# A change to a kernel

A Trainium2 kernel in Tile. Each change is traced through the code before it is run; then its result is given, and at the end why.

## The inputs

From the reference program:

~~~python
D_MODEL = 1024
BATCH = 1
SEQ = 2048
DEPTH = 1
HEAD_DIM = 64
N_HEADS_A = 8
N_KV_A = 2
GROUP_A = N_HEADS_A // N_KV_A
WINDOW_A = 128
N_HEADS_B = 8
DILATED_PATTERNS = ((128, 1), (512, 4), (2048, 16))
WIDTH_A = N_HEADS_A * HEAD_DIM
WIDTH_B = N_HEADS_B * HEAD_DIM
D_MIX = WIDTH_A + WIDTH_B
KV_WIDTH_A = N_KV_A * HEAD_DIM
D_IN_PROJ = WIDTH_A + 2 * KV_WIDTH_A + 3 * WIDTH_B
N_BIAS_HEADS = N_HEADS_A + N_HEADS_B
NUM_BUCKETS = 32
MAX_DISTANCE = 1024
D_FF = 4 * D_MODEL
PLE_DIM = 256
EPS = 1e-6
NEG = -1e30
kernel_name = "hybrid_wingqa_dilated_sandwich_layer"
_drawn_inputs = setup_inputs
def setup_inputs(seed: int = 0) -> dict:
    key = jax.random.key(seed)
    ks = jax.random.split(key, 20)
    nrm = lambda k, shape, scale: (jax.random.normal(k, shape, jnp.float32) * scale)
    gain = lambda k, n: 1.0 + nrm(k, (DEPTH, n), 0.02)
    return {
        "x": nrm(ks[0], (BATCH, SEQ, D_MODEL), 1.0),
        "p": nrm(ks[1], (DEPTH, BATCH, SEQ, PLE_DIM), 1.0),
        "rel_bias_table": nrm(ks[2], (NUM_BUCKETS, N_BIAS_HEADS), 0.5),
        "g_pre_mix": gain(ks[3], D_MODEL),
        "w_in": nrm(ks[4], (DEPTH, D_MODEL, D_IN_PROJ), D_MODEL ** -0.5),
        "sink_a": nrm(ks[5], (DEPTH, N_HEADS_A), 0.5),
        "g_out_a": gain(ks[6], WIDTH_A),
        "g_out_b": gain(ks[7], WIDTH_B),
        "w_o": nrm(ks[8], (DEPTH, D_MIX, D_MODEL), D_MIX ** -0.5),
        "g_post_mix": gain(ks[9], D_MODEL),
        "g_pre_mlp": gain(ks[10], D_MODEL),
        "w_up": nrm(ks[11], (DEPTH, D_MODEL, D_FF), D_MODEL ** -0.5),
        "w_down": nrm(ks[12], (DEPTH, D_FF, D_MODEL), D_FF ** -0.5),
        "g_post_mlp": gain(ks[13], D_MODEL),
        "w_ple_proj": nrm(ks[14], (DEPTH, PLE_DIM, D_MODEL), PLE_DIM ** -0.5),
        "w_ple_gate": nrm(ks[15], (DEPTH, D_MODEL, D_MODEL), D_MODEL ** -0.5),
        "b_ple_gate": nrm(ks[16], (DEPTH, D_MODEL), 0.02),
        "g_post_ple": gain(ks[17], D_MODEL),
    }
def setup_inputs(seed=0):
    import zlib
    import numpy as np
    out = dict(_drawn_inputs(seed))
    spreads = {}
    factors = {'sink_a': 8.0,
     'g_out_a': 21.637,
     'g_out_b': 22.469,
     'g_post_mix': 11.269,
     'g_pre_mlp': 15.962,
     'g_post_mlp': 18.641,
     'b_ple_gate': 29.97,
     'g_post_ple': 25.605}
    for name, (base, spread) in spreads.items():
        noise = np.random.default_rng([zlib.crc32(name.encode()), seed]).standard_normal(out[name].shape)
        drawn = base * np.exp(spread * noise) if base else spread * noise
        out[name] = __import__('jax').numpy.asarray(drawn.astype(out[name].dtype))
    for name, factor in factors.items():
        out[name] = (out[name] * factor).astype(out[name].dtype)
    return out
~~~

## The kernel

This version passes the check below. Parts that the changes do not touch are left out, as marked.

~~~python
import itertools
import math
from contextlib import ExitStack
import numpy as np
import concourse.bacc as _bacc
import concourse.bass as bass
import concourse.tile as tile
from concourse import mybir
from concourse.bass_utils import run_bass_kernel_spmd
F32 = mybir.dt.float32
F32R = mybir.dt.float32r
AF = mybir.ActivationFunctionType
ALU = mybir.AluOpType
PSUM = bass.MemoryType.PSUM
DRAM = bass.MemoryType.DRAM
D = 1024
S = 2048
DH = 64
NH = 8
R = 16
NA = 128
DIN = 2304
DFF = 4096
PLE = 256
EPS = 1e-6
BIG = 1e30
NR = 512
NREP = 36
PATTERNS = (1, 4, 16)
VA0, VA1 = 640, 768
def _bucket(rel):
    half, max_exact = 16, 8
    n = np.abs(rel)
    nf = np.maximum(n, 1).astype(np.float32)
    large = max_exact + (
        np.log(nf / np.float32(max_exact)) / np.float32(math.log(1024 / max_exact))
        * np.float32(half - max_exact)
    ).astype(np.int32)
    large = np.minimum(large, half - 1)
    return np.where(rel > 0, half, 0) + np.where(n < max_exact, n, large)
def _constants():
    rel = np.arange(NR) - 255
    onehot = np.zeros((32, 4, NR), np.float32)
    mask = np.zeros((16, 4, NR), np.float32)
    for i, (dil, half) in enumerate(((1, 128), (1, 64), (4, 64), (16, 64))):
        b = _bucket(rel * dil)
        onehot[b, i, np.arange(NR)] = 1.0
        mask[:, i, :] = np.where(np.abs(rel) <= half, 0.0, BIG)[None]
    return onehot, mask, np.repeat(np.eye(32, dtype=np.float32), 64, axis=1)
def layer(ctx, tc, a, out):
    nc = tc.nc
    pe, act, dve, pool, sp = nc.tensor, nc.scalar, nc.vector, nc.gpsimd, nc.sync
# ... lines 53 to 61 left out
    def bcast(ap2, n):
        return bass.AP(tensor=ap2.tensor, offset=ap2.offset, ap=[[0, 128], [1, n]])
    dram = ctx.enter_context(tc.tile_pool(name="dram", bufs=1, space=DRAM))
    cst = ctx.enter_context(tc.tile_pool(name="cst", bufs=1, reuse_waits="tile"))
    sml = ctx.enter_context(tc.tile_pool(name="sml", bufs=6, reuse_waits="tile"))
    qkd = [dram.tile([128, S], F32, name=f"qkd{i}") for i in range(13)]
    vad = dram.tile([S, 128], F32, name="vad")
    vb3 = dram.tile([16, 128, 512], F32, name="vb3")
    vb1a = dram.tile([4, 128, 512], F32, name="vb1a")
    vb1o = dram.tile([15, 128, 512], F32, name="vb1o")
    vb2a = dram.tile([16, 128, 512], F32, name="vb2a")
    vb2o = dram.tile([12, 128, 512], F32, name="vb2o")
    oad = dram.tile([512, S], F32, name="oad")
    obd = [dram.tile([384, 512], F32, name=f"obd{i}") for i in range(4)]
    mad = dram.tile([S, D], F32, name="mad")
    hd = dram.tile([S, D], F32, name="hd")
    br = dram.tile([4, 8, NR], F32, name="br")
    skew = [dram.tile([8, NREP, NR], F32, name=f"sk{i}") for i in range(4)]
    vsp = dram.tile([2, 128, 8, 512], F32, name="vsp")
    pled = dram.tile([S, D], F32, name="pled")
    ident = cst.tile([128, 128], F32, name="ident")
    sp.dma_start(ident, a["ident"])
    nhalf = cst.tile([128, 1], F32, name="nhalf")
    pool.memset(nhalf, -0.5)
    ones = cst.tile([128, 1], F32, name="ones")
    pool.memset(ones, 1.0)
    gains = {}
    def load_gain(n, *srcs):
        gains[n] = cst.tile([128, 8], F32, name=n + "_t")
        w = 8 // len(srcs)
        for i, src in enumerate(srcs):
            sp.dma_start(gains[n][:, w * i : w * i + w], src.rearrange("o (k p) -> p (o k)", p=128))
    def row_ap(v, off, ap):
        return bass.AP(tensor=v.tensor, offset=v.offset + off, ap=ap)
    def rstd_of(ms):
        v = sml.tile([128, 1], F32, name="var", tag="var")
        dve.tensor_scalar_add(v, ms, EPS)
        r = sml.tile([128, 1], F32, name="rstd", tag="rstd")
        pool.tensor_tensor(r, v, nhalf, op=ALU.pow)
        return r
    def rms(src, junk):
        ms = sml.tile([128, 1], F32, name="ms", tag="ms")
        act.activation(junk, src, AF.Square, scale=1.0 / 32.0, accum_out=ms)
        return rstd_of(ms)
    def split(src, hi, lo):
        act.activation(hi, src, AF.Copy)
        dve.tensor_sub(lo, src, hi.bitcast(F32))
    def split_scaled(src, hi, lo, g):
        act.activation(hi, src, AF.Copy, scale=g)
        dve.scalar_tensor_tensor(lo, src, g, hi.bitcast(F32), op0=ALU.mult, op1=ALU.subtract)
    def mm3(ps, n, lh, ll, rh, rl):
        for k in range(n):
            pe.matmul(ps, lh(k), rh(k), start=k == 0, stop=False)
            pe.matmul(ps, lh(k), rl(k), start=False, stop=False)
            pe.matmul(ps, ll(k), rh(k), start=False, stop=k == n - 1)
    def transpose_tile(src, nk, hi, lo, pst, tag):
        for k0 in range(0, nk, 4):
            n = min(4, nk - k0)
            ps = pst.tile([128, 4, 128], F32, name=tag, tag=tag)
            for k in range(n):
                pe.transpose(ps[:, k, :], src[:, 128 * (k0 + k) : 128 * (k0 + k) + 128], ident)
            split(ps[:, 0:n, :], hi[:, k0 : k0 + n], lo[:, k0 : k0 + n])
    flip = [0, 2]
    def evac(dst, src):
        flip[0] = (flip[0] + 1) % flip[1]
        if flip[0] == 0:
            act.activation(dst, src, AF.Copy)
        else:
            dve.tensor_copy(dst, src)
    def run_items(items, lag2=2, lag3=3):
        for t in range(len(items) + lag3):
            for lag, stage_ in ((0, 0), (lag2, 1), (lag3, 2)):
                if 0 <= t - lag < len(items):
                    items[t - lag][stage_]()
    chunk_of = {}
    for c0 in list(range(0, 640, 128)) + list(range(768, 1792, 128)):
        chunk_of[c0] = len(chunk_of)
    load_gain("pre_mix", a["g_pre_mix"])
    def mm3_pieces(ps, n, lh, ll, rh, rl, per=2):
        for k in range(n):
            pe.matmul(ps, lh(k), rh(k), start=k == 0, stop=False)
            pe.matmul(ps, lh(k), rl(k), start=False, stop=False)
            pe.matmul(ps, ll(k), rh(k), start=False, stop=k == n - 1)
            if k % per == per - 1:
                yield
    def run(gen):
        for _ in gen:
            pass
    stage = ExitStack()
    ox = stage.enter_context(tc.tile_pool(name="ox", bufs=1, side="right", reuse_waits="tile"))
    sg = stage.enter_context(tc.tile_pool(name="sg", bufs=2, side="right", reuse_waits="tile"))
    raws = stage.enter_context(tc.tile_pool(name="raws", bufs=2, side="right", reuse_waits="tile"))
    wcp = stage.enter_context(tc.tile_pool(name="wcp", bufs=2, side="right", reuse_waits="tile"))
    u23 = ExitStack()
    up23 = u23.enter_context(tc.tile_pool(name="up23", bufs=1, side="right", reuse_waits="tile"))
    u01 = ExitStack()
    up01 = u01.enter_context(tc.tile_pool(name="up01", bufs=1, reuse_waits="tile"))
    u = []
    for tb in range(4):
        p_ = up01 if tb < 2 else up23
        u.append((p_.tile([128, 8, 512], F32R, name=f"uhi{tb}"), p_.tile([128, 8, 512], F32R, name=f"ulo{tb}")))
    def load_raw(c):
        raw = raws.tile([128, 8, 128], F32, name="wraw", tag="wraw")
        sp.dma_start(raw, w_in[:, :, c : c + 128])
        return raw
    def split_chunk(w, raw, ks):
        for k in ks:
            split_scaled(raw[:, k], w[:, 0, k], w[:, 1, k], gains["pre_mix"][:, k : k + 1])
    def load_chunk(pl, c):
        w = pl.tile([128, 2, 8, 128], F32R, name="wc", tag="wc")
        split_chunk(w, load_raw(c), range(8))
        return w
    def proj_chunk(w, c, tb, psm, pst, tag):
        uh, ul = u[tb]
        ps = psm.tile([128, 512], F32, name="psm", tag="psm")
        yield from mm3_pieces(ps, 8, lambda k: w[:, 0, k], lambda k: w[:, 1, k], lambda k: uh[:, k], lambda k: ul[:, k])
        t = sg.tile([128, 512], F32, name="sgt", tag="sgt")
        if c == VA0:
            evac(t, ps)
            pt = pst.tile([128, 4, 128], F32, name=tag, tag=tag)
            for j in range(4):
                pe.transpose(pt[:, j, :], t[:, 128 * j : 128 * j + 128], ident)
            t = sg.tile([128, 512], F32, name="sgt", tag="sgt")
            evac(t, pt.rearrange("p j n -> p (j n)"))
            act.dma_start(vad[512 * tb : 512 * tb + 512, :].rearrange("(j a) n -> a j n", j=4),
                         t.rearrange("a (j n) -> a j n", j=4))
            return
        if c < 512 or 768 <= c < 1280:
            act.activation(t, ps, AF.Copy, scale=-0.125)
        else:
            act.activation(t, ps, AF.Copy)
        act.dma_start(qkd[chunk_of[c]][:, 512 * tb : 512 * tb + 512], t)
    def store_v(t, r):
        b4, c4 = r // 4, r % 4
        row, chunk = 512, 128 * 512
        act.dma_start(vb3[r], t)
        act.dma_start(row_ap(vb1o, 8 * r * row, [[chunk, 15], [row, 8], [1, 512]]), t[4:124])
        for i, p0 in ((0, 0), (2, 112)):
            act.dma_start(row_ap(vb1a, i * chunk + 8 * r * row, [[chunk, 2], [row, 8], [1, 512]]), t[p0 : p0 + 16])
        act.dma_start(row_ap(vb2a, 4 * c4 * chunk + 32 * b4 * row, [[chunk, 4], [row, 32], [1, 512]]), t)
        act.dma_start(row_ap(vb2o, 3 * c4 * chunk + 32 * b4 * row, [[chunk, 3], [row, 32], [1, 512]]), t[16:112])
    def natural(dst, src, half, eng):
        eng(dst.rearrange("p (a r) -> p a r", r=R)[:, :, 8 * half : 8 * half + 8], src.rearrange("p (r a) -> p a r", r=8))
    def a_half(q, pair, half):
        raw = raws.tile([128, S // 2], F32, name="wraw", tag="wraw")
        sp.dma_start(raw, qkd[pair][:, half * S // 2 : (half + 1) * S // 2])
        return lambda: natural(q, raw, half, pool.tensor_copy)
    with ExitStack() as st:
        pst = st.enter_context(tc.tile_pool(name="pst", bufs=3, space=PSUM, reuse_waits="tile"))
        psm = st.enter_context(tc.tile_pool(name="psm", bufs=5, space=PSUM, reuse_waits="tile"))
        with ExitStack() as st1:
            w1 = st1.enter_context(tc.tile_pool(name="w1", bufs=2, side="right", reuse_waits="tile"))
            xp = st1.enter_context(tc.tile_pool(name="xp", bufs=3, side="right", reuse_waits="tile"))
            def prep_tile(tb, j):
                xt = xp.tile([128, D], F32, name="xt", tag="xt")
                sp.dma_start(xt, x_v[4 * tb + j])
                xn = xp.tile([128, D], F32, name="xn", tag="xn", bufs=2)
                r = rms(xt, xn)
                pool.tensor_scalar(xn, xt, r, 1.0, op0=ALU.mult, op1=ALU.mult)
                ts_ = slice(128 * j, 128 * j + 128)
                transpose_tile(xn, 8, u[tb][0][:, :, ts_], u[tb][1][:, :, ts_], pst, "pst")
# ... lines 223 to 235 left out
        with ExitStack() as st1:
            tp = st1.enter_context(tc.tile_pool(name="tp", bufs=1, side="right", reuse_waits="tile"))
            tab = tp.tile([32, 16], F32, name="tab")
            sp.dma_start(tab, a["rel_bias_table"])
            oh = tp.tile([32, 4, NR], F32, name="oh")
            sp.dma_start(oh, a["onehot"])
            mk = tp.tile([16, 4, NR], F32, name="mk")
            sp.dma_start(mk, a["mask"])
            for c in (256, 384):
                w = load_chunk(wcp, c)
                for tb in range(4):
                    run(proj_chunk(w, c, tb, psm, pst, "pst"))
                    if c == 256:
                        ps = pst.tile([16, NR], F32, name="bps", tag="pst")
# ... lines 250 to 254 left out
        with ExitStack() as st1:
            wvp = st1.enter_context(tc.tile_pool(name="wvp", bufs=1, side="right", reuse_waits="tile"))
            wv = wvp.tile([128, 2, 8, 512], F32R, name="wv")
            for k in range(8):
                if k % 2 == 0:
                    raw = raws.tile([128, 2, 512], F32, name="wraw", tag="wraw")
                    sp.dma_start(raw, w_in[:, k : k + 2, 1792:2304])
                split_scaled(raw[:, k % 2], wv[:, 0, k], wv[:, 1, k], gains["pre_mix"][:, k : k + 1])
            for r in range(16):
                uh, ul = u[r // 4]
                ts_ = slice(128 * (r % 4), 128 * (r % 4) + 128)
                ps = psm.tile([128, 512], F32, name="psm", tag="psm")
                mm3(ps, 8, lambda k: uh[:, k, ts_], lambda k: ul[:, k, ts_], lambda k: wv[:, 0, k], lambda k: wv[:, 1, k])
                t = sg.tile([128, 512], F32, name="sgt", tag="sgt")
                act.activation(t, ps, AF.Copy)
                store_v(t, r)
        att_a = ExitStack()
        qp = att_a.enter_context(tc.tile_pool(name="qp", bufs=2, side="right", reuse_waits="tile"))
        kp = att_a.enter_context(tc.tile_pool(name="kp", bufs=1, side="right", reuse_waits="tile"))
        kts = []
        for o in (0, 1):
            kt = kp.tile([128, S], F32, name=f"kt{o}")
            if o == 0:
                sp.dma_start(kt, qkd[4])
            else:
                sp.dma_start(kt[0:64], qkd[4][64:128])
                sp.dma_start(kt[64:128], qkd[4][0:64])
            kts.append(kt)
        q_next = qp.tile([128, S], F32, name="q", tag="q")
        for half in range(2):
            a_half(q_next, 0, half)()
        for c in [c for p in range(4) for c in (768 + 128 * p, 1280 + 128 * p)]:
# ... lines 287 to 289 left out
            for tb in range(2):
# ... lines 291 to 293 left out
    psm = att_ps.enter_context(tc.tile_pool(name="psm", bufs=2, space=PSUM, reuse_waits="tile"))
    ps_o = att_ps.enter_context(tc.tile_pool(name="ps_o", bufs=1, space=PSUM, reuse_waits="tile"))
    ps_t = att_ps.enter_context(tc.tile_pool(name="ps_t", bufs=2, space=PSUM, reuse_waits="tile"))
    ps_s = att_ps.enter_context(tc.tile_pool(name="ps_s", bufs=3, space=PSUM, reuse_waits="tile"))
    ordered = att_ps.enter_context(ExitStack())
    ordered.enter_context(tc.manual_schedule(engines=set(ORDERED)))
    HH = [slice(0, 64), slice(64, 128)]
    attb = ExitStack()
    bpre = attb.enter_context(tc.tile_pool(name="bpre", bufs=1, reuse_waits="tile"))
    vps = {2: bpre}
    kps = [bpre, None]
    def load_q(pair):
        q = bpre.tile([128, S], F32, name="bq", tag="bq")
        sp.dma_start(q, qkd[5 + pair])
        return q
    def load_k(pair):
        k = kps[pair % 2].tile([128, S], F32, name="bk", tag="bk")
        sp.dma_start(k, qkd[9 + pair])
        return k
    def load_v(pair, p):
        cols = slice(128 * pair, 128 * pair + 128)
        srcs = ((vb1a, vb1o), (vb2a, vb2o), (vb3,))[p]
        v = vps[p].tile([128, (19, 28, 16)[p], 128], F32, name=f"v{p}", tag=f"v{p}")
        n = 0
        for src in srcs:
            sp.dma_start(v[:, n : n + src.shape[0]], src[:, :, cols].rearrange("c p n -> p c n"))
            n += src.shape[0]
        return v
    def load_b3(pair):
        bs = []
        for hh in range(2):
            b = bpre.tile([128, 128], F32, name="b3", tag=f"b3{hh}")
            sp.dma_start(b, row_ap(skew[3], (2 * pair + hh) * NREP * NR + 255, [[NR - 8, 16], [NR - 1, 8], [1, 128]]))
            bs.append(b)
        return bs
    def load_text(i, h):
        text = raws.tile([128, 384], F32, name="text", tag="wraw")
        sp.dma_start(text, row_ap(skew[i], h * NREP * NR + 127, [[NR - 8, 16], [NR - 1, 8], [1, 384]]))
        return text
    clock, todo = [0], {}
    def later(dt, fn):
        todo.setdefault(clock[0] + dt, []).append(fn)
    def tick():
        while clock[0] in todo:
            for fn in todo.pop(clock[0]):
                fn()
        clock[0] += 1
    class Pipe:
        def __init__(self, between):
            self.items, self.t, self.between = [], 0, between
        def step(self):
            for stage_, lag in ((0, 0), (3, 3), (2, 2), (1, 0)):
                if 0 <= self.t - lag < len(self.items):
                    self.items[self.t - lag][stage_]()
            self.between(self.t)
            tick()
            self.t += 1
        def push(self, items):
            for item in items:
                self.items.append(item)
                self.step()
        def drain(self):
            for _ in range(3):
                self.step()
    st_b = {}
    with ExitStack() as st:
        ap2 = st.enter_context(tc.tile_pool(name="ap2", bufs=1, reuse_waits="tile"))
        ep = st.enter_context(tc.tile_pool(name="ep", bufs=4, reuse_waits="tile"))
        pp = st.enter_context(tc.tile_pool(name="pp", bufs=4, reuse_waits="tile"))
        bp = st.enter_context(tc.tile_pool(name="bp", bufs=2, reuse_waits="tile"))
        nsink = ap2.tile([128, 8], F32, name="nsink")
        sp.dma_start(nsink, bcast(a["sink_a"], 8))
        dve.tensor_scalar_mul(nsink, nsink, -1.0)
        va = ap2.tile([128, 16, 128], F32, name="va")
        def bias_a(b, h):
            text = load_text(0, h)
            return lambda: pool.tensor_copy(b.rearrange("p (k r a) -> p k r a", k=3, r=R),
                                            text.rearrange("p (k a r) -> p k r a", k=3, r=R))
        def new_bias():
            return [bp.tile([128, 384], F32, name="bt", tag=f"bt{hh}") for hh in range(2)]
# ... lines 374 to 376 left out
        def prefetch_a(pair):
            q, b = qp.tile([128, S], F32, name="q", tag="q"), new_bias()
            st_a["next"] = (q, b)
            starts = [lambda: a_half(q, pair, 0), lambda: a_half(q, pair, 1), lambda: bias_a(b[0], 2 * pair),
                      lambda: bias_a(b[1], 2 * pair + 1)]
            for i, start in enumerate(starts):
                later(2 * i, lambda start=start: later(2, start()))
        for kb in range(16):
            sp.dma_start(va[:, kb, :], row_ap(vad, 8 * kb * 128, [[128 * 128, 16], [128, 8], [1, 128]]))
        def normalise():
            e, dn, off = st_a["rd"].pop(0)
            rd = sml.tile([128, 2], F32, name="rd", tag="rd")
            dve.reciprocal(rd, dn)
            for hh in range(2):
                pool.tensor_scalar(e[:, hh, off:384], e[:, hh, off:384], rd[:, hh : hh + 1], 1.0,
                                   op0=ALU.mult, op1=ALU.mult)
        def a_item(pair, n):
# ... lines 394 to 400 left out
            def scores():
                if n == 0:
                    st_a["q"], st_a["b"] = st_a["next"]
                if n == 3 and pair < 3:
                    prefetch_a(pair + 1)
                box.update(q=st_a["q"], b=st_a["b"])
                ps = box["ps"] = [ps_s.tile([128, 512], F32, name="ps_s", tag="ps_s") for _ in range(2)]
                for hh in range(2):
                    kk = kts[(hh + g) % 2].rearrange("p (r a) -> p r a", r=R)[HH[hh], :, 8 * lo_b : 8 * hi_b + 8]
                    pe.matmul(ps[hh][:, 0:w], box["q"][HH[hh], 128 * n : 128 * n + 128],
                              kk.rearrange("p r (k a) -> p k r a", a=8), start=True, stop=True)
            def probs():
                if st_a["rd"]:
                    normalise()
                e = box["e"] = ep.tile([128, 2, 392], F32, name="e", tag="e")
                pool.tensor_copy(e[:, :, 384], nsink[:, 2 * pair : 2 * pair + 2])
                dn = sml.tile([128, 2], F32, name="dn", tag="dn")
                for hh in range(2):
                    tm = sml.tile([128, 1], F32, name="tm", tag="tm")
# ... lines 420 to 426 left out
            def turn():
                box["et"] = []
                for hh in range(2):
                    pt = ps_t.tile([128, 4, 128], F32, name="pt", tag="pt")
                    for kb in range(nb):
                        pe.transpose(pt[:, kb, :], box["e"][:, hh, off + 128 * kb : off + 128 * kb + 128], ident)
                    et = pp.tile([128, 3, 128], F32, name="et", tag="et")
                    if hh:
                        act.activation(et[:, 0:nb], pt[:, 0:nb], AF.Copy)
                    else:
                        dve.tensor_copy(et[:, 0:nb], pt[:, 0:nb])
                    box["et"].append(et)
            def values():
                if n % 4 == 0:
                    st_a["po"] = ps_o.tile([128, 512], F32, name="po", tag="po")
                if n == 0:
                    st_a["o"] = ap2.tile([128, S], F32, name="oc", tag="oc")
# ... lines 444 to 456 left out
        def rest_of_qk():
            cs = [c for p in range(4) for c in (768 + 128 * p, 1280 + 128 * p)]
            w = w_next
            for i, c in enumerate(cs):
                nxt = raw = None
                for n, tb in enumerate((2, 3)):
                    for m, _ in enumerate(proj_chunk(w, c, tb, psm, ps_t, "pt")):
                        if i < 7 and n == 0 and m == 0:
                            raw = load_raw(cs[i + 1])
                            nxt = wcp.tile([128, 2, 8, 128], F32R, name="wc", tag="wc")
                        if i < 7 and 4 * n + m >= 3:
                            j = 4 * n + m - 3
                            split_chunk(nxt, raw, range(2 * j, min(2 * j + 2, 8)))
                        yield
                w = nxt
# ... lines 472 to 474 left out
        def feed(t):
            if t == 57:
                st_b["q"] = load_q(0)
                st_b["k"] = {0: load_k(0)}
                st_b["v"] = {(0, 2): load_v(0, 2)}
                st_b["b"] = {(0, 2): load_b3(0)}
            next(fill, None)
# ... lines 482 to 490 left out
    def load_o(pl, opl, otag, pst, tag, src, t, last=None):
        o = opl.tile([128, 4, 128], F32, name="o", tag=otag)
        n = 4 if last is None else 3
        sp.dma_start(o[:, 0:n], src[:, 128 * t : 128 * t + 128].rearrange("(c p) s -> p c s", p=128))
        def halves():
            oh_ = pl.tile([128, 4, 128], F32R, name="oh_", tag="oh_")
            ol_ = pl.tile([128, 4, 128], F32R, name="ol_", tag="ol_")
            split(o[:, 0:n], oh_[:, 0:n], ol_[:, 0:n])
            act.activation(o[:, 0:n], o[:, 0:n], AF.Square)
            if last is not None:
                split(last, oh_[:, 3], ol_[:, 3])
                act.activation(o[:, 3], last, AF.Square)
            pool.tensor_tensor(o[:, 0:2], o[:, 0:2], o[:, 2:4], op=ALU.add)
            pool.tensor_tensor(o[:, 0], o[:, 0], o[:, 1], op=ALU.add)
            return oh_, ol_
        def norm():
            ps = pst.tile([128, 1], F32, name="pss", tag=tag)
            pe.matmul(ps, o[:, 0], ones, start=True, stop=True)
            ms = sml.tile([128, 1], F32, name="mso", tag="mso")
            dve.tensor_scalar(ms, ps, 1.0 / 512.0, EPS, op0=ALU.mult, op1=ALU.add)
            ro = sml.tile([128, 1], F32, name="ro", tag="ro")
            pool.tensor_tensor(ro, ms, nhalf, op=ALU.pow)
            return ro
        return halves, norm
    def load_wo_k(pl, tag, bufs, kk):
        raw = raws.tile([128, 1024], F32, name="wraw", tag="wraw")
        sp.dma_start(raw, w_o[:, kk, :])
        def halves():
            w = pl.tile([128, 2, 8, 128], F32R, name="wo", tag=tag, bufs=bufs).rearrange("p t k n -> p t (k n)")
            split_scaled(raw, w[:, 0], w[:, 1], gains["out"][:, kk : kk + 1])
            return w[:, 0], w[:, 1]
        return halves
    def load_wo(grp, to):
        def part(k):
            if k < 4:
                halves = load_wo_k(*((wcp, "wc", 2) if k < 2 else (wop, f"wo{k}", 1)), 4 * grp + k)
                later(2, lambda: (to.append(halves()), part(k + 1)))
        part(0)
    A1 = [0, 8, 112, 120] + [8 * c - 4 for c in range(1, 16)]
    wopx = ExitStack()
    wop = wopx.enter_context(tc.tile_pool(name="wop", bufs=2, side="right", reuse_waits="tile"))
    om = ox.tile([128, S], F32, name="om")
    with ExitStack() as st:
        bm = st.enter_context(tc.tile_pool(name="bm", bufs=1, reuse_waits="tile"))
        ep = st.enter_context(tc.tile_pool(name="ep", bufs=3, reuse_waits="tile"))
        pp = st.enter_context(tc.tile_pool(name="pp", bufs=2, reuse_waits="tile"))
        bp = st.enter_context(tc.tile_pool(name="bp", bufs=1, reuse_waits="tile"))
        xp = st.enter_context(tc.tile_pool(name="xp", bufs=1, side="right", reuse_waits="tile"))
        kps[1] = vps[0] = vps[1] = bm
        ops_ = bm.tile([128, 4, S], F32, name="ops")
        def op_of(pair, p):
            return (1, 2, 0 if pair % 2 == 0 else 3)[p]
        def load_bias(pair, i):
            bs = []
            def copies(text, b):
                for v in range(3):
                    src = text[:, 64 * v : 64 * v + 256]
                    if i == 1:
                        pool.tensor_copy(b[:, v].rearrange("p (k r a) -> p k r a", k=2, r=R),
                                         src.rearrange("p (k a r) -> p k r a", k=2, r=R))
                    else:
                        pool.tensor_copy(b[:, v].rearrange("p (k b a) -> p k b a", k=2, b=4),
                                         src.rearrange("p (k a b) -> p k b a", k=2, b=4))
            def part(hh):
                text, b = load_text(i, 2 * pair + hh), bs[hh]
                later(2, lambda: copies(text, b))
            for hh in range(2):
                bs.append(bp.tile([128, 3, 256], F32, name=f"b{i}", tag=f"b{i}{hh}"))
                later(hh, lambda hh=hh: part(hh))
            return bs
        def views(t, p):
            if p == 0:
                return t.rearrange("p (r a) -> p r a", r=R)
            return t.rearrange("p (b c a) -> p b c a", b=4, c=4)
        mixers = []
        sel = xp.tile([32, S], F32R, name="sel")
        def load_sel():
            def part(hf):
                raw = raws.tile([32, S // 2], F32, name="sraw", tag="wraw")
                sp.dma_start(raw, a["sel"][:, hf * S // 2 : (hf + 1) * S // 2])
                later(2, lambda: act.activation(sel[:, hf * S // 2 : (hf + 1) * S // 2], raw, AF.Copy))
            part(0)
            part(1)
        def b_item(pair, p, bank, half):
# ... lines 575 to 579 left out
            def place(j):
                q, qn, kk, v = box["q"], box["qn"], box["k"], box["vt"]
                if p == 0:
# ... lines 583 to 585 left out
                    return (qn[:, 128 * n : 128 * n + 128],
                            views(kk, 0)[:, :, a0 : a0 + 16].rearrange("p r (k a) -> p k r a", k=2), var,
                            [v[:, A1.index(a0 + 8 * c)] for c in range(2)])
                if p == 1:
                    c4, m = bank, j
                    var = 2 if m == 0 else (0 if m == 3 else 1)
                    a0 = 32 * m - 32 + 16 * var
                    return (qn[:, 512 * m + c4 : 512 * m + 512 : 4],
                            views(kk, 1)[:, :, c4, a0 : a0 + 64].rearrange("p b (k a) -> p k b a", k=2), var,
                            [v[:, 4 * c4 + a0 // 32 + c if a0 % 32 == 0 else 16 + 3 * c4 + a0 // 32 + c] for c in range(2)])
                r = 4 * bank + j
                rs = slice(128 * r, 128 * r + 128)
                return q[:, rs], kk[:, rs], None, [v[:, r]]
            def scores():
                if first_ and p == 2:
# ... lines 601 to 607 left out
                    st_b["tm"] = [bp.tile([128, 32], F32, name=f"tm{i}", tag=f"tm{i}", bufs=2) for i in range(3)]
                    st_b["dn"] = [bp.tile([128, 32], F32, name=f"dn{i}", tag=f"dn{i}", bufs=2) for i in range(3)]
                    st_b["qn"] = bm.tile([128, S], F32, name="qn", tag="qn")
# ... lines 611 to 615 left out
                ps = box["ps"] = [ps_s.tile([128, 512], F32, name="ps_s", tag="ps_s") for _ in range(2)]
# ... lines 617 to 622 left out
            def probs():
                e = box["e"] = ep.tile([128, 2, 512], F32, name="e", tag="e")
# ... lines 625 to 637 left out
            def turn():
                box["et"] = []
                for hh in range(2):
                    pt = ps_t.tile([128, 512], F32, name="pt", tag="pt")
# ... lines 642 to 646 left out
                    et = pp.tile([128, 512], F32, name="et", tag="et")
# ... lines 648 to 651 left out
            def values():
                if half == 0:
                    st_b["po"] = ps_o.tile([128, 512], F32, name="po", tag="po")
# ... lines 655 to 675 left out
        def mix(pair, tms, dns):
            sd = dram.tile([4, 32, 128], F32, name=f"sd{pair}")
            sv = xp.tile([32, 2, 3, 128], F32, name="sv", tag="sv")
            lo_ = min(op_of(pair, p) for p in range(3))
            s0, s2 = 1 - lo_, op_of(pair, 2) - lo_
            for kind, srcs in enumerate((tms, dns)):
                px = ps_t.tile([32, 3, 128], F32, name="px", tag="pt")
                for p in range(3):
                    pe.transpose(px[:, p, :], srcs[p], ident)
                tr = xp.tile([32, 2, 128], F32, name="tr", tag=f"tr{kind}")
# ... lines 686 to 698 left out
            mn = xp.tile([32, 128], F32, name="mn", tag="mn")
            dve.tensor_tensor(mn, sv[:, 0, 0, :], sv[:, 0, 1, :], op=ALU.min)
            dve.tensor_tensor(mn, mn, sv[:, 0, 2, :], op=ALU.min)
            wt = xp.tile([32, 3, 128], F32, name="wt", tag="wt")
# ... lines 703 to 707 left out
            z = xp.tile([32, 128], F32, name="z", tag="mn")
            dve.tensor_add(z, wd[:, 0, :], wd[:, 1, :])
            dve.tensor_add(z, z, wd[:, 2, :])
            rz = xp.tile([32, 128], F32, name="rz", tag="rz")
            dve.reciprocal(rz, z)
            dve.tensor_mul(wt, wt, rz.unsqueeze(1).to_broadcast([32, 3, 128]))
            ch = xp.tile([32, 3, 128], F32R, name="ch", tag="ch")
            cl = xp.tile([32, 3, 128], F32R, name="cl", tag="cl")
            act.activation(ch, wt, AF.Copy)
            yield
            dve.tensor_sub(cl, wt, ch.bitcast(F32))
            order = range(8) if pair < 3 else (4, 5, 6, 7, 0, 1, 2, 3)
            for n, rr in enumerate(order):
                for r in (2 * rr, 2 * rr + 1):
                    ps = ps_s.tile([128, 512], F32, name="cps", tag="ps_s")
# ... lines 723 to 736 left out
        def wo_first():
# ... lines 738 to 743 left out
            for t in range(16):
                ro = norm()
                for hf in range(2):
                    cs = slice(512 * hf, 512 * hf + 512)
                    ps = psm.tile([128, 512], F32, name="psm", tag="psm")
# ... lines 749 to 757 left out
                    mx = sg.tile([128, 512], F32, name="sgt", tag="sgt")
# ... lines 759 to 763 left out
        def ple():
            pw = [pl.tile([128, S], F32R, name="pw", tag=tag).rearrange("p (k n) -> p k n", k=2)
                  for pl, tag in ((bpre, "bk"), (bpre, "bq"))]
            raw = []
            for k in range(2):
                raw.append(raws.tile([128, 1024], F32, name="wraw", tag="wraw"))
# ... lines 770 to 773 left out
            def fetch(t):
                p_t = raws.tile([128, PLE], F32, name="p_t", tag="wraw")
                sp.dma_start(p_t, p_v[t])
                return p_t
            def prep(p_t):
                ph_ = wop.tile([128, 4, 128], F32R, name="oh_", tag="oh_")
                pl_ = wop.tile([128, 4, 128], F32R, name="ol_", tag="ol_")
                transpose_tile(p_t, 2, ph_, pl_, ps_t, "pt")
                return ph_, pl_
# ... lines 783 to 786 left out
            for t in range(16):
                ph_, pl_ = cur
                p0, p1 = p1, fetch(t + 2) if t < 14 else None
                for hf in range(2):
                    cs = slice(512 * hf, 512 * hf + 512)
                    ps = psm.tile([128, 512], F32, name="psm", tag="psm")
# ... lines 793 to 796 left out
                    mx = sg.tile([128, 512], F32, name="sgt", tag="sgt")
# ... lines 798 to 802 left out
        def advance():
            for m in list(mixers):
                if next(m, 0) == 0:
                    mixers.remove(m)
        def feed_b(t):
            advance()
            if 11 <= t < 84:
                if t % 12 != 5:
                    next(fill1, None)
            elif t >= 84:
                if t == 84:
                    run(fill1)
                    load_wo(1, st_b["wb"])
                if t >= 86:
                    next(fill2)
# ... lines 818 to 831 left out
    vtp = mlp.enter_context(tc.tile_pool(name="vtp", bufs=1, reuse_waits="tile"))
    def new_vt(i):
        return [vtp.tile([128, 8, 512], F32R, name=f"vt{i}{j}", tag=f"vt{i}{j}") for j in range(2)]
    vt = [new_vt(0), new_vt(1)]
    count = [0, 0]
    def f_weights(fc):
        i = count[0] % 2
        count[0] += 1
        uh = fu[i].tile([128, 8, 256], F32R, name="uph", tag=f"uph{i}")
        ul = fu[i].tile([128, 8, 256], F32R, name="upl", tag=f"upl{i}")
        for k4 in range(2):
            raw = fr.tile([128, 4, 256], F32, name="upraw", tag="wraw")
# ... lines 844 to 848 left out
        for f in range(2):
            i = count[1] % 3
            count[1] += 1
            raw = fr.tile([128, D], F32, name="dnraw", tag="wraw")
            sp.dma_start(raw, w_dn[:, 2 * fc + f, :])
            th = fd[i].tile([128, D], F32R, name="dnh", tag=f"dnh{i}")
            tl = fd[i].tile([128, D], F32R, name="dnl", tag=f"dnl{i}")
# ... lines 856 to 858 left out
    with ExitStack() as st:
        h2 = st.enter_context(tc.tile_pool(name="h2", bufs=3, reuse_waits="tile"))
        np_ = st.enter_context(tc.tile_pool(name="np_", bufs=3, reuse_waits="tile"))
        vs_ = st.enter_context(tc.tile_pool(name="vs_", bufs=2, reuse_waits="tile"))
        mp = st.enter_context(tc.tile_pool(name="mp", bufs=3, side="right", reuse_waits="tile"))
        gp = st.enter_context(tc.tile_pool(name="gp", bufs=1, side="right", reuse_waits="tile"))
        psm = itertools.cycle([st.enter_context(tc.tile_pool(name=f"psm{i}", bufs=1, space=PSUM, reuse_waits="tile"))
                               for i in range(5)])
        pst = st.enter_context(tc.tile_pool(name="pst", bufs=3, space=PSUM, reuse_waits="tile"))
        wb = st_b["wb"]
        gb = gp.tile([128, D], F32, name="gb")
        sp.dma_start(gb, bcast(a["g_post_mix"], D))
        def c_item(t):
            box = {}
            def s1():
                box["o"] = load_o(h2, h2, "o", pst, "pst", obd[t // 4], t % 4, om[:, 128 * t : 128 * t + 128])
                box["o"] = (*box["o"][0](), box["o"][1]())
                mx = mp.tile([128, D], F32, name="mx", tag="mx", bufs=4)
                sp.dma_start(mx, mad[128 * t : 128 * t + 128, :])
                xt = mp.tile([128, D], F32, name="xt", tag="xt")
                sp.dma_start(xt, x_v[t])
                box.update(mx=mx, xt=xt)
            def s2():
                oh_, ol_, ro = box["o"]
                mx, xt = box["mx"], box["xt"]
                for hf in range(2):
                    cs = slice(512 * hf, 512 * hf + 512)
                    ps = next(psm).tile([128, 512], F32, name="psm", tag="psm")
# ... lines 887 to 889 left out
                vn = np_.tile([128, D], F32, name="vn", tag="vn")
# ... lines 891 to 898 left out
            def s3():
# ... lines 900 to 906 left out
                vs = vs_.tile([128, 8, 128], F32, name="vs", tag="vs")
                for k0 in (0, 4):
                    ps = pst.tile([128, 4, 128], F32, name="pst", tag="pst")
# ... lines 910 to 918 left out
    with ExitStack() as st:
        stack = [st]
        def right(name, bufs=1):
            return (stack[-1]).enter_context(tc.tile_pool(name=name, bufs=bufs, side="right", reuse_waits="tile"))
# ... lines 923 to 928 left out
        psu = stack[1].enter_context(tc.tile_pool(name="psu", bufs=2, space=PSUM, reuse_waits="tile"))
        psd = stack[1].enter_context(tc.tile_pool(name="psd", bufs=4, space=PSUM, reuse_waits="tile"))
        gb = acp.tile([128, D], F32, name="gb")
        sp.dma_start(gb, bcast(a["g_post_mlp"], D))
        def post(half, accs, tiles=range(8)):
            for t in tiles:
                r16 = 8 * half + t
                acc = accs[t]
                h1 = fr.tile([128, D], F32, name="h1", tag="wraw")
                sp.dma_start(h1, hd[128 * r16 : 128 * r16 + 128, :])
                ms = sml.tile([128, 2], F32, name="ms2", tag="ms2")
                for hf in range(2):
                    junk = rp.tile([128, 512], F32, name="rl", tag="rl")
                    act.activation(junk, acc[:, 512 * hf : 512 * hf + 512], AF.Square, scale=1.0 / 32.0,
                                   accum_out=ms[:, hf : hf + 1])
                mt = sml.tile([128, 1], F32, name="mt", tag="mt")
# ... lines 945 to 950 left out
        for half in range(2):
            accs = None
            for fc in range(16):
# ... lines 954 to 956 left out
                ah = [ap_.tile([128, 1024], F32R, name="ah", tag="ah") for _ in range(2)]
                al = [ap_.tile([128, 1024], F32R, name="al", tag="al") for _ in range(2)]
                for i in range(2):
                    for f in range(2):
                        fs = slice(128 * f, 128 * f + 128)
                        ps = psu.tile([128, 512], F32, name="psu", tag=f"psu{i}")
                        mm3(ps, 8, lambda k: uh[:, k, fs], lambda k: ul[:, k, fs],
                            lambda k: vt[i][0][:, k, :], lambda k: vt[i][1][:, k, :])
                        rl = rp.tile([128, 512], F32, name="rl", tag="rl")
# ... lines 966 to 969 left out
                    if fc == 15:
                        vt[i] = new_vt(i)
                        for k in range(0, 8, 2):
                            raw = fr.tile([128, 2, 512], F32, name="vraw", tag="wraw")
# ... lines 974 to 979 left out
                if fc == 0:
                    accs = [acp.tile([128, D], F32, name=f"acc{t}", tag=f"acc{t}") for t in range(8)]
                for t in range(8):
                    tk = slice(128 * t, 128 * t + 128)
                    for hf in range(2):
                        cs = slice(512 * hf, 512 * hf + 512)
                        ps = psd.tile([128, 512], F32, name="psd", tag="psd")
# ... lines 987 to 994 left out
        hp = st.enter_context(tc.tile_pool(name="hp", bufs=2, reuse_waits="tile"))
        wp = st.enter_context(tc.tile_pool(name="wp", bufs=1, reuse_waits="tile"))
        pst = st.enter_context(tc.tile_pool(name="pst", bufs=3, space=PSUM, reuse_waits="tile"))
        psm = st.enter_context(tc.tile_pool(name="psm", bufs=5, space=PSUM, reuse_waits="tile"))
        gp = wp.tile([128, D], F32, name="gp")
        bb = wp.tile([128, D], F32, name="bb")
        def d_item(t):
            box = {}
            def s1():
                h = hp.tile([128, D], F32, name="h2", tag="h2", bufs=3)
                sp.dma_start(h, hd[128 * t : 128 * t + 128, :])
                pl = hp.tile([128, D], F32, name="pl", tag="pl", bufs=3)
                sp.dma_start(pl, pled[128 * t : 128 * t + 128, :])
                if t == 1:
                    sp.dma_start(bb, bcast(a["b_ple_gate"], D))
                    sp.dma_start(gp, bcast(a["g_post_ple"], D))
                box.update(h=h, pl=pl)
            def s2():
                hh_ = hp.tile([128, 8, 128], F32R, name="hh_", tag="hh_")
                hl_ = hp.tile([128, 8, 128], F32R, name="hl_", tag="hl_")
                transpose_tile(box["h"], 8, hh_, hl_, pst, "pst")
                box.update(hh=hh_, hl=hl_)
            def s3():
                y = hp.tile([128, D], F32, name="y", tag="y")
                if t == 15:
                    ms = sml.tile([128, 2], F32, name="ms2", tag="ms2")
                for hf in range(2):
                    cs = slice(512 * hf, 512 * hf + 512)
                    ps = psm.tile([128, 512], F32, name="psm", tag="psm")
# ... lines 1024 to 1036 left out
                else:
                    mt = sml.tile([128, 1], F32, name="mt", tag="mt")
# ... lines 1039 to 1043 left out
            def s0():
                if t < 8:
                    post(*pending, [t])
# ... lines 1047 to 1049 left out
NAMES = ("x", "p", "rel_bias_table", "g_pre_mix", "w_in", "sink_a", "g_out_a", "g_out_b", "w_o", "g_post_mix",
         "g_pre_mlp", "w_up", "w_down", "g_post_mlp", "w_ple_proj", "w_ple_gate", "b_ple_gate", "g_post_ple")
ORDERED = (mybir.EngineType.PE, mybir.EngineType.Activation, mybir.EngineType.DVE, mybir.EngineType.Pool, mybir.EngineType.SP)
def kernel(**inputs):
# ... lines 1054 to 1060 left out
    aps = {
        n: nc.dram_tensor(f"in_{n}_dram", v.shape, mybir.dt.from_np(v.dtype), kind="ExternalInput").ap()
        for n, v in arrays.items()
    }
    out = nc.dram_tensor("out_0_dram", (1, S, D), F32, kind="ExternalOutput").ap()
# ... lines 1066 to 1070 left out
~~~

## The check

Each version is built for the chip and then run in the instruction-level simulator with its race detector on. The run must end, and the outputs must be finite and agree with the reference within bounds. A version can fail by a data race, a semaphore race, a deadlock, NaN or inf, wrong values, a read of memory that it has not written, or a refusal by the build. The simulator fills memory that was never written with NaN and refuses most reads of bytes that still belong to an earlier tile. Tile gives a tile its slot at its first write; tiles of one tag take their slots in the order in which the code first writes them, while other ready work may be reordered; a deadlock over slots is found when the kernel is built.

## Change 1, to the kernel above

~~~diff
--- before.py
+++ after.py
@@ -69,8 +69,6 @@
     vb3 = dram.tile([16, 128, 512], F32, name="vb3")
     vb1a = dram.tile([4, 128, 512], F32, name="vb1a")
     vb1o = dram.tile([15, 128, 512], F32, name="vb1o")
-    vb2a = dram.tile([16, 128, 512], F32, name="vb2a")
-    vb2o = dram.tile([12, 128, 512], F32, name="vb2o")
     oad = dram.tile([512, S], F32, name="oad")
     obd = [dram.tile([384, 512], F32, name=f"obd{i}") for i in range(4)]
     mad = dram.tile([S, D], F32, name="mad")
@@ -191,15 +189,6 @@
         else:
             act.activation(t, ps, AF.Copy)
         act.dma_start(qkd[chunk_of[c]][:, 512 * tb : 512 * tb + 512], t)
-    def store_v(t, r):
-        b4, c4 = r // 4, r % 4
-        row, chunk = 512, 128 * 512
-        act.dma_start(vb3[r], t)
-        act.dma_start(row_ap(vb1o, 8 * r * row, [[chunk, 15], [row, 8], [1, 512]]), t[4:124])
-        for i, p0 in ((0, 0), (2, 112)):
-            act.dma_start(row_ap(vb1a, i * chunk + 8 * r * row, [[chunk, 2], [row, 8], [1, 512]]), t[p0 : p0 + 16])
-        act.dma_start(row_ap(vb2a, 4 * c4 * chunk + 32 * b4 * row, [[chunk, 4], [row, 32], [1, 512]]), t)
-        act.dma_start(row_ap(vb2o, 3 * c4 * chunk + 32 * b4 * row, [[chunk, 3], [row, 32], [1, 512]]), t[16:112])
     def natural(dst, src, half, eng):
         eng(dst.rearrange("p (a r) -> p a r", r=R)[:, :, 8 * half : 8 * half + 8], src.rearrange("p (r a) -> p a r", r=8))
     def a_half(q, pair, half):
@@ -267,26 +256,29 @@
                 mm3(ps, 8, lambda k: uh[:, k, ts_], lambda k: ul[:, k, ts_], lambda k: wv[:, 0, k], lambda k: wv[:, 1, k])
                 t = sg.tile([128, 512], F32, name="sgt", tag="sgt")
                 act.activation(t, ps, AF.Copy)
-                store_v(t, r)
+                act.dma_start(vb3[r], t)
         att_a = ExitStack()
         qp = att_a.enter_context(tc.tile_pool(name="qp", bufs=2, side="right", reuse_waits="tile"))
         kp = att_a.enter_context(tc.tile_pool(name="kp", bufs=1, side="right", reuse_waits="tile"))
         kts = []
-        for o in (0, 1):
-            kt = kp.tile([128, S], F32, name=f"kt{o}")
-            if o == 0:
-                sp.dma_start(kt, qkd[4])
-            else:
-                sp.dma_start(kt[0:64], qkd[4][64:128])
-                sp.dma_start(kt[64:128], qkd[4][0:64])
-            kts.append(kt)
-        q_next = qp.tile([128, S], F32, name="q", tag="q")
-        for half in range(2):
-            a_half(q_next, 0, half)()
+        def load_group_a():
+            for o in (0, 1):
+                kt = kp.tile([128, S], F32, name=f"kt{o}")
+                if o == 0:
+                    sp.dma_start(kt, qkd[4])
+                else:
+                    sp.dma_start(kt[0:64], qkd[4][64:128])
+                    sp.dma_start(kt[64:128], qkd[4][0:64])
+                kts.append(kt)
+            q_next = qp.tile([128, S], F32, name="q", tag="q")
+            for half in range(2):
+                a_half(q_next, 0, half)()
+            return q_next
         for c in [c for p in range(4) for c in (768 + 128 * p, 1280 + 128 * p)]:
             w = load_chunk(wcp, c)
             if c == 1664:
                 w_next = load_chunk(wcp, 768)
+                q_next = load_group_a()
             for tb in range(2):
                 run(proj_chunk(w, c, tb, psm, pst, "pst"))
     u01.close()
@@ -310,14 +302,28 @@
         k = kps[pair % 2].tile([128, S], F32, name="bk", tag="bk")
         sp.dma_start(k, qkd[9 + pair])
         return k
+    VROW, VCHUNK = 512, 128 * 512
+    def relay_v():
+        n = 8 * VROW
+        sp.dma_start(row_ap(vb1o, 0, [[n, 16], [VCHUNK, 15], [1, n]]), row_ap(vb3, 4 * VROW, [[VCHUNK, 16], [n, 15], [1, n]]))
+        for i, a0 in ((0, 0), (2, 112)):
+            sp.dma_start(row_ap(vb1a, i * VCHUNK, [[n, 16], [VCHUNK, 2], [1, n]]),
+                         row_ap(vb3, a0 * VROW, [[VCHUNK, 16], [n, 2], [1, n]]))
     def load_v(pair, p):
-        cols = slice(128 * pair, 128 * pair + 128)
-        srcs = ((vb1a, vb1o), (vb2a, vb2o), (vb3,))[p]
-        v = vps[p].tile([128, (19, 28, 16)[p], 128], F32, name=f"v{p}", tag=f"v{p}")
-        n = 0
-        for src in srcs:
-            sp.dma_start(v[:, n : n + src.shape[0]], src[:, :, cols].rearrange("c p n -> p c n"))
-            n += src.shape[0]
+        c0 = 128 * pair
+        cols = slice(c0, c0 + 128)
+        v = vps[p].tile([128, (19, 32, 16)[p], 128], F32, name=f"v{p}", tag=f"v{p}")
+        if p == 2:
+            sp.dma_start(v, vb3[:, :, cols].rearrange("c p n -> p c n"))
+        elif p == 0:
+            sp.dma_start(v[:, 0:4, :], vb1a[:, :, cols].rearrange("c p n -> p c n"))
+            sp.dma_start(v[:, 4:19, :], vb1o[:, :, cols].rearrange("c p n -> p c n"))
+        else:
+            for b4 in range(4):
+                for n, a0 in ((0, 0), (16, 16)):
+                    m = 15 if n and b4 == 3 else 16
+                    sp.dma_start(v[32 * b4 : 32 * b4 + 32, n : n + m, :],
+                                 row_ap(vb3, 4 * b4 * VCHUNK + a0 * VROW + c0, [[VROW, 32], [32 * VROW, m], [1, 128]]))
         return v
     def load_b3(pair):
         bs = []
@@ -381,8 +387,6 @@
                       lambda: bias_a(b[1], 2 * pair + 1)]
             for i, start in enumerate(starts):
                 later(2 * i, lambda start=start: later(2, start()))
-        for kb in range(16):
-            sp.dma_start(va[:, kb, :], row_ap(vad, 8 * kb * 128, [[128 * 128, 16], [128, 8], [1, 128]]))
         def normalise():
             e, dn, off = st_a["rd"].pop(0)
             rd = sml.tile([128, 2], F32, name="rd", tag="rd")
@@ -472,6 +476,9 @@
         fill = rest_of_qk()
         for _ in range(5):
             next(fill)
+        for kb in range(16):
+            sp.dma_start(va[:, kb, :], row_ap(vad, 8 * kb * 128, [[128 * 128, 16], [128, 8], [1, 128]]))
+        relay_v()
         def feed(t):
             if t == 57:
                 st_b["q"] = load_q(0)
@@ -592,7 +599,7 @@
                     a0 = 32 * m - 32 + 16 * var
                     return (qn[:, 512 * m + c4 : 512 * m + 512 : 4],
                             views(kk, 1)[:, :, c4, a0 : a0 + 64].rearrange("p b (k a) -> p k b a", k=2), var,
-                            [v[:, 4 * c4 + a0 // 32 + c if a0 % 32 == 0 else 16 + 3 * c4 + a0 // 32 + c] for c in range(2)])
+                            [v[:, 4 * c4 + a0 // 32 + c + (16 if a0 % 32 else 0)] for c in range(2)])
                 r = 4 * bank + j
                 rs = slice(128 * r, 128 * r + 128)
                 return q[:, rs], kk[:, rs], None, [v[:, r]]
@@ -711,8 +718,8 @@
             rz = xp.tile([32, 128], F32, name="rz", tag="rz")
             dve.reciprocal(rz, z)
             dve.tensor_mul(wt, wt, rz.unsqueeze(1).to_broadcast([32, 3, 128]))
-            ch = xp.tile([32, 3, 128], F32R, name="ch", tag="ch")
-            cl = xp.tile([32, 3, 128], F32R, name="cl", tag="cl")
+            wr = xp.tile([32, 2, 3, 128], F32R, name="wr", tag="sv")
+            ch, cl = wr[:, 0], wr[:, 1]
             act.activation(ch, wt, AF.Copy)
             yield
             dve.tensor_sub(cl, wt, ch.bitcast(F32))
~~~

### Trace

1. Hunks in order.
- DRAM tiles `vb2a` and `vb2o` go.
- `store_v` goes; each V tile is stored once, `act.dma_start(vb3[r], t)`.
- `load_group_a` wraps the `kt0`, `kt1` and first `q` loads (`kp`, `qp`, `raws` tag `wraw`) and runs at `c == 1664`.
- `relay_v` fills `vb1o` and `vb1a` from `vb3`. `load_v` for p=1 reads `vb3` directly into `[128, 32, 128]`, formerly 28 chunks.
- The sixteen `va` loads move after five `next(fill)`; `relay_v()` follows.
- The p=1 chunk index becomes `4*c4 + a0//32 + c + (16 if a0 % 32 else 0)`.
- `ch` and `cl` become halves of `wr`, tag `sv`.

2. `vb1o`: does the relay give the old layout? The old store for r put `t[4:124]` at offset `8*r*row`, dims `[[chunk,15],[row,8],[1,512]]`. So chunk c, row 8r+i held a = 4+8c+i. With n = 4096, the new destination `[[n,16],[VCHUNK,15],[1,n]]` reaches r*4096 + c*65536, which is row 8r of chunk c, eight rows long. The source is 4*512 + r*65536 + c*4096, which is a = 4+8c in `vb3[r]`. First trip: r=0,c=0 takes a 4..11 to rows 0..7. Middle: r=7,c=6 takes a 52..59 to rows 56..63. Last: r=15,c=14 takes a 116..123 to rows 120..127. The source ends at 2048+983040+61440 = 1046528, below 1048576. The destination ends at 61440+917504+4096 = 983040, exactly the tile. Layout equal.

3. `vb1a`: i=0 takes a 0..15 to chunks 0 and 1; i=2 starts at a0=112 and takes 112..127 to chunks 2 and 3. `A1` begins `[0, 8, 112, 120]`, which agrees. The last source element is at 57344+983040+8192 = 1048576, exactly the end. All 19 chunks are written.

4. Are the relay DMAs legal and ordered? Both sides are DRAM, F32, with equal shapes and contiguous 16 KiB innermost runs; there is no cast, so the SP queue is allowed. The outer dim 16 gives 240 runs for `vb1o`, far below 65,535 descriptors per engine even if a run is cut further. No destination element is named twice: steps 4096 and 65536 with run 4096 tile distinct ranges. The writers of `vb3` are the sixteen `act.dma_start(vb3[r], t)`. The Trainium skill's DMA page says that a dependent DMA needs the earlier completion semaphore, since a queue gives no such order. Here both sides are accesses of tracked DRAM tiles, and `row_ap` keeps `v.tensor`, the form already used for `vad` and `vb1o`; Tile emits those waits. The readers in `load_v(pair, 0)` likewise follow the relay in the code: `bm` and `vps[0]` exist only in the later block. Closed.

5. p=1 direct load: does each partition hold the right row? The old layout had partition 32*b4+i of chunk 4*c4+k equal to r=4*b4+c4, a=32k+i. The new source is row 512*b4 + a0 + i + 32j. With a0=0, j=4*c4+k gives row 128*(4*b4+c4)+32k+i, which is the same. With a0=16 it is a = 16+32k+i for k=0..2; k=3 straddles two r and is junk. First: b4=0,j=0 is rows 0..31. Middle: b4=2,a0=16,j=5 is r=9, a 48..79. Last: b4=3,a0=16,m=15 ends at row 1536+16+31+448 = 2031, below 2048. With m=16 at b4=2 the end is 1024+16+31+480 = 1551, inside. The destination `v[32*b4:32*b4+32, n:n+m, :]` has shape [32,m,128], matching the source, and takes its partitions from dim 0.

6. `v[96:128, 31]` is never written. Does a matmul read it? m=0, var=2: a0=0, chunks 4*c4+0,1. m=1, var=1: a0=16, chunks 16+4*c4+0,1. m=2: a0=48, chunks 16+4*c4+1,2. m=3, var=0: a0=64, chunks 4*c4+2,3. The largest odd index is 16+12+2 = 30, and junk chunks 19, 23, 27 and 31 are not selected. The unwritten bytes and the straddling rows are both out of reach.

7. Space: `v1` in `bm` grows from 28*512 = 14336 to 16384 bytes per partition, +2048. In `xp`, alive at the same time, `ch` and `cl` at 3*128*4 = 1536 each disappear, −3072. `wr` is 2*3*128*4 = 3072, the size of `sv`. The net is −1024 bytes; padding changes nothing, as all are multiples of 32 bytes. In the A block `va` is unchanged. It fits.

8. Does `wr` overwrite a live `sv`? Printed reads of `sv` are in the `mn` minima. `wt` and `wd` are formed in lines partly left out, but `z` consumes `wd` and `rz` multiplies `wt` before `act.activation(ch, wt, AF.Copy)`, the first write of `wr`. The input of that write is `wt`, its own tile. Even if `wd` were a view of `sv`, its last printed use precedes this. A slot wait from Activation to earlier DVE reads points backwards in the manual order, so there is no cycle there.

9. Does the next pair's `sv` meet a live `wr`? That write now waits for the combination matmuls reading `ch` and `cl`, and the single slot forbids two overlapping `mix` generators. A pair appears to have 3 patterns × 4 banks × 2 halves = 24 items, and `advance()` moves each mixer once per step. The printed loop has eight `rr` rounds of two r, so up to about 16 yields plus a few for the head would finish within 24. The yields in the left-out lines cannot be counted; this stays a small residual risk of deadlock.

10. Dtypes: `wr` is F32R, `ch` is written by Activation and `cl` by DVE, both as F32R outputs. `ch.bitcast(F32)` on a slice follows the pattern of `split`. Partition start is unchanged at 0, and each half keeps a dense [3,128] block.

11. Group A loads: `qkd[4]` is c=512, projected before this loop (the call is in left-out lines). The chunk list ends in 1664, so the function runs once, returns `q_next`, and appends both `kts` before `a_item` runs. At that point `wcp` holds `w` and `w_next`, two slots, as before. The two `wraw` tiles of `a_half` are each consumed by an immediate `natural` copy, so neither slot is held across a later request.

12. `va` loads: they now follow five fill steps on SP. The readers are `values` in a_item (partly left out), issued through the pipe after `feed` is defined. `vad` was written by Activation DMAs in `proj_chunk` at c=640, with no dependence on fill work. SP therefore waits only for earlier-issued work. The old order needed nothing from `va` sooner, and the five fill steps use `wcp`, `raws`, `psm` and `u` only. Closed.

13. Weighing: addresses, bounds and space close with numbers. The riskiest new access is the p=1 read through 32 chunks, closed by `+ (16 if a0 % 32 else 0)` with largest odd index 30 and by `m = 15 if n and b4 == 3 else 16`. The shared `sv` tag is the leftover doubt, as a possible cycle between mixers. The forecast is that the version passes.

Verdict before the run: it passes the check (chance of passing: 87 in 100).

### Result

The version passed the check. It also gave the right result on a Trainium2 chip.

## Why change 1 passed

A near version was refused by the build:

~~~text
ValueError: Not enough space for pool "xp" with 18.5 kb per partition, max_allocated=0 in MemoryType.SB. There was 17.3125 kb per partition left
  Pool allocated at kernel.py:545
  line 1073, in kernel: with tile.TileContext(nc, schedule_with_timeline_sim=True) as tc, ExitStack() as ctx:
~~~

From that version to this one:

~~~diff
--- before.py
+++ after.py
@@ -719,6 +719,6 @@
             dve.reciprocal(rz, z)
             dve.tensor_mul(wt, wt, rz.unsqueeze(1).to_broadcast([32, 3, 128]))
-            ch = xp.tile([32, 3, 128], F32R, name="ch", tag="ch")
-            cl = xp.tile([32, 3, 128], F32R, name="cl", tag="cl")
+            wr = xp.tile([32, 2, 3, 128], F32R, name="wr", tag="sv")
+            ch, cl = wr[:, 0], wr[:, 1]
             act.activation(ch, wt, AF.Copy)
             yield
~~~

The riskiest point is space beside the enlarged `v1`. In `load_v` its chunk count goes from 28 to 32 of 512 bytes per partition, so `bm` grows by 2 KiB. The printed `xp` tiles are `sel` 8 KiB, `sv` 3, two `tr` tags 2, `mn` 0.5, `wt` 1.5, `rz` 0.5, and in the near version `ch` and `cl` at 1.5 each: 18.5 KiB, the message's figure. It had 17.3125 KiB left, 1.1875 too little. Before the growth the same place would have had 19.3125 KiB, if nothing else there moved, enough for 18.5.

The line `wr = xp.tile([32, 2, 3, 128], F32R, name="wr", tag="sv")` removes the two tags and takes the 3 KiB slot of `sv`. `xp` then needs 15.5 KiB and leaves 1.8125. The rule, from the code's pools and the message, is that each tag of a pool costs its own bytes and the pool must fit in what is left. Reuse is sound because `z` has read `wd`, and `wt` has its final value in its own tile, before `act.activation(ch, wt, AF.Copy)`, the first write of `wr`; the lines forming `wd` are left out, so its link to `sv` is only likely.

The trace in hindsight. Step 7 decides it: +2048 bytes in `bm`, −3072 in `xp`, net −1024. The near version's refusal confirms that a saving of at least 1.1875 KiB was needed, and the merge gives 3.

Step 12 is false where it says the five fill steps use "`wcp`, `raws`, `psm` and `u` only". `mm3_pieces` with n = 8 and per = 2 yields four times per block, so the fifth `next(fill)` also finishes tb = 2: it writes a `sgt` tile and sends it to `qkd[5]`. The SP loads still follow without a cycle.

Step 9's count of up to 16 yields, and step 8's link from `wd` to `sv`, rest on left-out lines; the pass settles that no deadlock and no wrong overwrite occurred. Step 11's projection of `qkd[4]` is also in left-out lines.

To carry over. When a tile in one pool grows, add up in bytes the pools alive with it; if a tag is merged to pay for the growth, check that the last read of the old tile precedes the first write of the new one.
